# A change to a kernel

A Trainium2 kernel in Tile. Each change is traced through the code before it is run; then its result is given, and at the end why.

## The inputs

From the reference program:

~~~python
D_MODEL = 2048
BATCH = 1
SEQ = 512
DEPTH = 1
D_HGRN = D_MODEL // 2
HGRN_HEAD_DIM = 128
HGRN_HEADS = D_HGRN // HGRN_HEAD_DIM
D_CONV = D_MODEL - D_HGRN
D_MIX = D_HGRN + D_CONV
CONV_WIDTH = 3
CHUNK = 64
D_FF = -(-8 * D_MODEL // (3 * 256)) * 256
EPS = 1e-6
SPLIT_SIZES = (D_HGRN, D_HGRN, D_HGRN, D_HGRN, D_HGRN, D_CONV, D_CONV, D_CONV)
D_IN_PROJ = sum(SPLIT_SIZES)
SPLIT_OFFSETS = [int(o) for o in np.cumsum(SPLIT_SIZES)[:-1]]
kernel_name = "bidir_hgrn2_shortconv_hybrid"
_drawn_inputs = setup_inputs
def setup_inputs(seed: int = 0) -> dict:
    key = jax.random.key(seed)
    ks = jax.random.split(key, 12)
    f32 = jnp.float32
    nrm = lambda k, shape, fan_in: jax.random.normal(k, shape, f32) * (fan_in ** -0.5)
    return {
        "x": jax.random.normal(ks[0], (BATCH, SEQ, D_MODEL), f32),
        "attn_norm_w": 1.0 + 0.02 * jax.random.normal(ks[1], (DEPTH, D_MODEL), f32),
        "w_in": nrm(ks[2], (DEPTH, D_MODEL, D_IN_PROJ), D_MODEL),
        "lb_fwd": 0.1 * jax.random.normal(ks[3], (DEPTH, D_HGRN), f32),
        "lb_bwd": 0.1 * jax.random.normal(ks[4], (DEPTH, D_HGRN), f32),
        "hgrn_norm_w": 1.0 + 0.02 * jax.random.normal(ks[5], (DEPTH, D_HGRN), f32),
        "conv_w": nrm(ks[6], (DEPTH, CONV_WIDTH, D_CONV), CONV_WIDTH),
        "w_out": nrm(ks[7], (DEPTH, D_MIX, D_MODEL), D_MIX),
        "ffn_norm_w": 1.0 + 0.02 * jax.random.normal(ks[8], (DEPTH, D_MODEL), f32),
        "w_gate_up": nrm(ks[9], (DEPTH, D_MODEL, 2 * D_FF), D_MODEL),
        "w_down": nrm(ks[10], (DEPTH, D_FF, D_MODEL), D_FF),
        "final_norm_w": 1.0 + 0.02 * jax.random.normal(ks[11], (D_MODEL,), f32),
    }
def setup_inputs(seed=0):
    import zlib
    import numpy as np
    out = dict(_drawn_inputs(seed))
    spreads = {}
    factors = {'hgrn_norm_w': 7.588, 'ffn_norm_w': 4.744, 'final_norm_w': 2.903}
    for name, (base, spread) in spreads.items():
        noise = np.random.default_rng([zlib.crc32(name.encode()), seed]).standard_normal(out[name].shape)
        drawn = base * np.exp(spread * noise) if base else spread * noise
        out[name] = __import__('jax').numpy.asarray(drawn.astype(out[name].dtype))
    for name, factor in factors.items():
        out[name] = (out[name] * factor).astype(out[name].dtype)
    return out
~~~

## The kernel

This version passes the check below. Parts that the changes do not touch are left out, as marked.

~~~python
import math
from contextlib import ExitStack
import concourse.bass as bass
import concourse.tile as tile
from concourse import mybir
F32 = mybir.dt.float32
F32R = mybir.dt.float32r
I32 = mybir.dt.int32
AF = mybir.ActivationFunctionType
ALU = mybir.AluOpType
PSUM = bass.MemoryType.PSUM
DRAM = bass.MemoryType.DRAM
P = 128
T = 512
DM = 2048
# ... lines 16 to 21 stand in the diff
H = T // 2
QW = 8 * P
NJ = [8, 8, 6]
PDELAY, PRATE = 4, 4
PLAIN = [(), (1, 2, 4), (), ()]
RAWB, HLB = 4, 5
SPN, TPN, HPN = 39, 9, 19
C_ATT, C_LBF, C_LBB, C_HN, C_CV, C_FFN, C_FIN = 0, 16, 24, 32, 40, 64, 80
NSM = 96
def vap(t, off, dims):
    a = t[:]
    return bass.AP(a.tensor, a.offset + off, [list(a.ap[0])] + [list(d) for d in dims])
class K:
    def __init__(self, ctx, tc):
        self.tc, self.nc, self.ctx = tc, tc.nc, ctx
        self.n = 0
        self.const = self.pool(ctx, "const", 1)
        self.wp = self.pool(ctx, "wp", 3)
        self.dp = self.pool(ctx, "dp", 1, DRAM)
    def pool(self, ctx, name, bufs, space=None, **kw):
        if space is not None:
            kw["space"] = space
        return ctx.enter_context(self.tc.tile_pool(name=name, bufs=bufs, **kw))
    def nm(self, s):
        self.n += 1
        return f"{s}_{self.n}"
    def slot(self, dt=F32, pool=None):
        return (pool or self.tp).tile([P, T], dt, tag="s", name=self.nm("s"))
    def bank(self, tag):
        return self.ps.tile([P, T], F32, tag=tag, name=self.nm(tag), bufs=self.banks[tag])
    def constants(self, small):
# ... lines 53 to 58 left out
        self.sm = c.tile([P, NSM], F32, name="sm")
        nc.scalar.dma_start(out=self.sm, in_=small)
        self.ones = c.tile([P, P], F32, name="ones")
# ... lines 62 to 90 left out
        rs = pool.tile([P, 16], F32, name="lb_r")
# ... lines 92 to 98 left out
    def sub(self, out, a, b):
        self.nc.vector.tensor_tensor(out=out, in0=a, in1=b, op=ALU.subtract)
    def add(self, out, a, b):
        self.nc.vector.tensor_tensor(out=out, in0=a, in1=b, op=ALU.add)
    def mul(self, out, a, b):
        self.nc.vector.tensor_tensor(out=out, in0=a, in1=b, op=ALU.mult)
    def split(self, hi, lo, src):
        self.nc.scalar.copy(hi, src)
        self.sub(lo, src, hi.bitcast(F32))
    def split_scaled(self, hi, lo, src, w):
        self.nc.scalar.activation(hi, src, AF.Copy, scale=w)
        self.nc.vector.scalar_tensor_tensor(out=lo, in0=src, scalar=w, in1=hi.bitcast(F32),
                                            op0=ALU.mult, op1=ALU.subtract)
    def hl(self, src, w=None, pool=None):
        pool = pool or self.sp
        hi, lo = self.slot(F32R, pool), self.slot(F32R, pool)
        if w is None:
            self.split(hi, lo, src)
        else:
            self.split_scaled(hi, lo, src, w)
        return hi, lo
    def load(self, dram, n=DM, pieces=1):
        raw = self.wp.tile([P, DM], F32, tag="raw", name=self.nm("raw"), bufs=RAWB)
        c = n // pieces
        for i in range(pieces):
            s = slice(i * c, (i + 1) * c)
            self.nc.sync.dma_start(out=raw[:, s], in_=dram[:, s])
        return raw
    def wsplit(self, src, n=QW, pieces=1):
        hi = self.wp.tile([P, QW], F32R, tag="hi", name=self.nm("hi"), bufs=HLB)
        lo = self.wp.tile([P, QW], F32R, tag="lo", name=self.nm("lo"), bufs=HLB)
        c = n // pieces
        for i in range(pieces):
            s = slice(i * c, (i + 1) * c)
            self.split(hi[:, s], lo[:, s], src[:, s])
        return hi, lo
    def weights(self, dram, n=DM, pieces=1):
        raw = self.load(dram, n, pieces)
        p = max(1, pieces * QW // n)
        return [self.wsplit(raw[:, c:min(c + QW, n)], min(QW, n - c), p) for c in range(0, n, QW)]
    def mm3(self, out, ahi, alo, bhi, blo, start, stop, **kw):
        mm = self.nc.tensor.matmul
# ... lines 141 to 172 stand in the diff
        if over is not None:
            nc.vector.reciprocal(out=ms[:, :g], in_=over[:, :g])
            self.mul(rc[:, :g], rc[:, :g], ms[:, :g])
        fill(2)
        diag = self.slot()
        nc.vector.tensor_tensor(
            out=vap(diag, 0, [[P, g], [1, P]]), in0=vap(self.ident, 0, [[0, g], [1, P]]),
            in1=vap(rc, 0, [[1, g], [0, P]]), op=ALU.mult)
        yield
        pb = self.bank("m")
        nc.tensor.matmul(pb[:, :tn], self.ones, diag[:, :tn], start=True, stop=True)
        yield rc, pb
    def stationary(self, Kt, B):
        kc = self.slot()
        self.nc.scalar.copy(vap(kc, 0, [[2 * B, T // (2 * B)], [B, 2], [1, B]]),
                            vap(Kt, 0, [[2 * B, T // (2 * B)], [T + B, 2], [1, B]]))
        return kc
    def recurrence(self, q, Kt, T1, V, res):
        nc = self.nc
        rp = self.rp
# ... lines 193 to 209 left out
        for lb in range(9):
            B = 1 << lb
            if B < P:
                ps = self.bank("r")
# ... lines 214 to 224 left out
            else:
                for d in range(2):
                    ps = self.bank("r")
# ... lines 228 to 246 left out
                Tn = rp.tile([P, 2, n // 2], F32, tag=f"T{n // 2}", name=self.nm("T"))
# ... lines 248 to 250 left out
                                          vap(ps, 0, [[P, 4], [1, P]]))
            else:
                nc.scalar.copy(vap(A, P, [[1280, 2], [384, 2], [1, P]]),
                               vap(ps, 0, [[256, 2], [128, 2], [1, P]]))
            yield
        yield "free"
        po = self.bank("r")
        for s in range(4):
            nc.tensor.matmul(po, V[s], A[:, s, :], start=(s == 0), stop=(s == 3))
        res.append(po)
def body(tc, xT, small, wi, wp, wo, wg, wd, out):
    with ExitStack() as ctx:
        k = K(ctx, tc)
        k.constants(small)
        k.sp = k.pool(ctx, "sp", SPN)
        k.tp = k.pool(ctx, "tp", TPN)
        k.ps = k.pool(ctx, "ps", 1, PSUM)
        k.banks = {"g": 4, "r": 3, "m": 1}
# ... lines 269 to 304 stand in the diff
        if pending:
            got = next(pending[0], "end")
# ... lines 307 to 322 stand in the diff
            k.mm3(outs[t], hT[kt][0][:, s], hT[kt][1][:, s], hi[:, e], lo[:, e],
                  kt == 0, kt == KT - 1)
# ... lines 325 to 383 stand in the diff
        nc.scalar.activation(sq, o, AF.Square)
        yield
        for r in k.rstd_steps(sq, P):
# ... lines 387 to 403 stand in the diff
        free.clear()
# ... lines 405 to 411 stand in the diff
            nc.vector.tensor_scalar(out=T1[:, d, :], in0=T1[:, d, :],
                                    scalar1=k.omlb[:, c:c + 1], scalar2=k.lb[:, c:c + 1],
# ... lines 414 to 457 stand in the diff
    def form(name, j, src):
        p = [p for p in FORMS if FORMS[p] == name][0]
        if p in PLAIN[0]:
            nc.sync.dma_start(out=fd[spilled.index(name), j, :, :H], in_=src)
            return
        f = k.slot(F32R, k.sp)
        k.split(f[:, :H], f[:, H:], src)
        if name in spilled:
# ... lines 466 to 472 stand in the diff
    for i in range(KT):
        j = i // 2
        e = j + 8 * (i % 2)
        ws = k.weights(wo[e])
        xs = k.slot()
        nc.sync.dma_start(out=xs, in_=xT[e])
        ps = k.gemm(ws, mhl)
        x1 = k.slot()
        k.add(x1, ps, xs)
        nc.sync.dma_start(out=x1d[e], in_=x1)
        if i == 0:
            total = k.slot()
            nc.scalar.activation(total, x1, AF.Square)
            rc, pb = next(steps)
            S = k.slot(pool=k.sp)
            nc.scalar.copy(S, pb)
        else:
            nc.scalar.activation(xs, x1, AF.Square)
# ... lines 491 to 495 left out
        if i % 2:
            b11, b12 = X[0][:, :H], X[0][:, H:]
            b21, b22 = X[1][:, :H], X[1][:, H:]
# ... lines 499 to 509 left out
    return F, k.rstd_steps(total, DM, over=rc)
ORDER = (1, 2, 4, 5, 6, 3, 7)
FORMS = {1: "b11", 2: "b21", 4: "t4", 5: "t1", 6: "t2", 3: "b22", 7: "t3"}
class Unit:
    def __init__(self, k, rows, F, dma=False, nj=8):
        self.k, self.rows, self.F, self.dma, self.nj = k, rows, F, dma, nj
    def load(self, row):
        n = self.nj * P
        r = self.k.load(self.rows[row], 2 * n)
        if row == 0:
            self.a11, self.a12 = r[:, :n], r[:, n:2 * n]
        else:
            self.a21, self.a22 = r[:, :n], r[:, n:2 * n]
            if self.dma:
                self.sum(self.a21, self.a22)
# ... lines 525 to 539 left out
    def wsplit(self, p):
        k, n = self.k, self.nj * P
        self.sums(p)
        src = getattr(self, {1: "a11", 2: "a12", 4: "a22", 5: "a21", 6: "a11", 3: "a12", 7: "a22"}[p])
        hi = k.wp.tile([P, QW], F32R, tag="hi", name=k.nm("hi"), bufs=HLB)[:, :n]
        k.nc.scalar.copy(hi, src)
        yield
        lo = k.wp.tile([P, QW], F32R, tag="lo", name=k.nm("lo"), bufs=HLB)[:, :n]
        k.sub(lo, src, hi.bitcast(F32))
        yield hi, lo
    def product(self, p, w):
        k = self.k
        bank = {1: "b", 2: "a", 3: "d", 4: "e", 5: "d", 6: "b", 7: "b"}[p]
        start = p in (1, 2, 4, 5)
        stop = p in (2, 3, 4, 7)
        if start:
            setattr(self, bank, k.bank("g" if bank in "bd" else "r"))
        ps = getattr(self, bank)
        for j in range(self.nj):
            s = slice(j * P, (j + 1) * P)
            bh, bl = self.F[FORMS[p], j]
            k.mm3(ps[:, :H], w[0][:, s], w[1][:, s], bh, bl, start and j == 0,
                  stop and j == self.nj - 1, skip_group_check=True)
    def post(self, p):
        k = self.k
        copy = k.nc.scalar.copy
        if p == 1:
            self.g, self.v = k.slot(), k.slot()
        g, v = self.g, self.v
        if p == 1:
            copy(g[:, :H], self.b[:, :H])
        elif p == 2:
            k.add(g[:, :H], g[:, :H], self.a[:, :H])
        elif p == 5:
            copy(v[:, :H], self.d[:, :H])
        elif p == 6:
            copy(g[:, H:], self.b[:, :H])
        elif p == 3:
            k.add(g[:, H:], g[:, H:], self.d[:, :H])
            self.s = k.slot()
        elif p == 7:
            copy(v[:, H:], self.b[:, :H])
    def lower(self):
        k, s, v = self.k, self.s, self.v
# ... lines 584 to 589 stand in the diff
        k, g = self.k, self.g
        if p == 3:
            k.mul(g, g, rho)
            k.nc.scalar.activation(self.s, g, AF.Sigmoid)
        elif p == 7:
            k.mul(g, g, rho)
            k.mul(g, g, self.s)
            k.mul(g, g, self.lower())
            done(g)
class Down(Unit):
    def post(self, p, add0, add1):
        super().post(p)
        if p == 7:
            for out, t in ((add0, self.g), (add1, self.lower())):
                self.k.nc.gpsimd.dma_start(out=out, in_=t, accum_op=ALU.add)
class Last(Unit):
    def post(self, p, x, y, done):
        k = self.k
        copy = k.nc.scalar.copy
# ... lines 609 to 628 left out
class Final(Last):
    order = (1, 2, 4, 6, 7, 5, 3)
    def sums(self, p):
# ... lines 632 to 637 left out
    def post(self, p, x, y, done):
        k = self.k
        copy = k.nc.scalar.copy
        lo, hi = slice(0, H), slice(H, T)
        if p == 1:
            copy(y[0][:, lo], self.b[:, :H])
            k.add(x[0][:, lo], x[0][:, lo], y[0][:, lo])
        elif p == 2:
            k.add(y[0][:, lo], x[0][:, lo], self.a[:, :H])
            done(y[0], lo)
        elif p == 4:
            k.add(x[1][:, lo], x[1][:, lo], self.e[:, :H])
        elif p == 6:
            k.add(x[0][:, hi], x[0][:, hi], self.b[:, :H])
        elif p == 7:
            k.add(y[1][:, lo], x[1][:, lo], self.b[:, :H])
            done(y[1], lo)
            k.add(x[1][:, hi], x[1][:, hi], self.b[:, :H])
        elif p == 5:
            k.add(y[1][:, hi], x[1][:, hi], self.d[:, :H])
            done(y[1], hi)
# ... lines 659 to 664 stand in the diff
    order = [16 * b + j + nj * i for b, nj in enumerate(NJ) for j in range(nj) for i in range(2)]
    later = []
    first = []
    rho = []
    def form(b, j, name, src, op=None, *ab):
        if op:
            op(src, *ab)
        i = list(FORMS.values()).index(name)
        if list(FORMS)[i] in PLAIN[1 + b]:
            nc.sync.dma_start(out=hfd[b, j, i, :, :H], in_=src)
            return
        f = k.slot(F32R)
        nc.scalar.copy(f[:, :H], src)
        yield
        k.sub(f[:, H:], src, f[:, :H].bitcast(F32))
        nc.sync.dma_start(out=hfd[b, j, i], in_=f.bitcast(F32))
    def forms(b, j, h0, h1):
        b11, b12, b21, b22 = h0[:, :H], h0[:, H:], h1[:, :H], h1[:, H:]
        before = None
        for args in (("b11", b11), ("b21", b21), ("b22", b22), ("t1", b11, k.sub, b12, b11),
                     ("t3", b12, k.sub, b22, b12), ("t2", b22, k.sub, b11, b22),
                     ("t4", b21, k.add, b21, b22)):
            now = form(b, j, *args)
            next(now, None)
            if before:
                next(before, None)
            before = now
            yield
        next(before, None)
    def done(n):
        def put(g):
            if n % 2 == 0:
                first.append(g)
            else:
                later.append(forms(n // 16, (n % 16) // 2, first.pop(), g))
        return put
    x, y = {}, {}
    sums = []
    def square(t, c):
        sq = k.slot()[:, c]
# ... lines 705 to 710 left out
    def finish(c, end):
        rs = k.rstd_steps(sums[0][:, c], DM, H, fill=fill)
        next(rs)
        yield
        _, pb = next(rs)
        if not end:
            R = k.slot()[:, :H]
# ... lines 718 to 733 left out
    def fill(n):
        for _ in range(n):
            if fin:
                next(fin[0], None)
    fin = []
    F = [F, {}, {}, {}]
    make = []
    for n in range(FT):
        f = order[n]
        make.append((lambda f=f, n=n: GateUp(k, (wg[f], wg[FT + f]), F[0], n > 3),
                     lambda u, p, n=n: u.post(p, rho[0] if rho else None, done(n))))
    for b in range(2):
        c = slice(b * DM, (b + 1) * DM)
        for d in range(8):
            make.append((lambda b=b, c=c, d=d: Down(k, (wd[d, :, c], wd[d + 8, :, c]), F[1 + b]),
                         lambda u, p, d=d: u.post(p, x1d[d], x1d[d + 8])))
    c = slice(2 * DM, DFF)
    for d in range(8):
        kind = Last if d < 6 else Final
        make.append((lambda d=d, kind=kind: kind(k, (wd[d, :, c], wd[d + 8, :, c]), F[3], d > 1, NJ[2]),
# ... lines 754 to 802 stand in the diff
        nj = 8 if phase == 0 else NJ[phase - 1]
        for j in range(nj):
            f = k.slot(F32R, pool=k.hp if p in (5, 6) or p == 3 and nj == 8 and j < HPN - 16 else k.sp)
            i = list(FORMS).index(p)
            src = fd[i - 3, j] if phase == 0 else hfd[phase - 1, j, i]
            if p in PLAIN[phase]:
                nc.sync.dma_start(out=f[:, H:].bitcast(F32), in_=src[:, :H])
                plain.append((step + PDELAY, f))
            else:
                nc.sync.dma_start(out=f.bitcast(F32), in_=src)
            F[phase][FORMS[p], j] = (f[:, :H], f[:, H:])
    def splits_due(i):
        while halves:
            f = halves.pop(0)
            k.sub(f[:, H:], f[:, H:].bitcast(F32), f[:, :H].bitcast(F32))
        while plain and plain[0][0] <= i and len(halves) < PRATE:
# ... lines 819 to 839 stand in the diff
        if i == len(steps) - 3:
            while later:
                work()
            f = finish(slice(0, H), False)
            next(f)
# ... lines 845 to 851 stand in the diff
            _, pb = next(rsteps)
            rho.append(k.slot(pool=k.sp))
# ... lines 854 to 862 stand in the diff
    next(end)
    fill(3)
    next(end)
    fill(KT)
    for _ in end:
        pass
    assert not wait
def layout(x, attn_norm_w, w_in, lb_fwd, lb_bwd, hgrn_norm_w, conv_w, w_out, ffn_norm_w,
           w_gate_up, w_down, final_norm_w):
    import numpy as np
    c = np.ascontiguousarray
    cols = lambda v: np.asarray(v).reshape(-1, P).T
    x, w_in, w_out = np.asarray(x), np.asarray(w_in)[0], np.asarray(w_out)[0]
    wgu, wdn = np.asarray(w_gate_up)[0], np.asarray(w_down)[0]
    conv = np.asarray(conv_w)[0].reshape(3, 8, P).transpose(2, 1, 0).reshape(P, 24)
# ... lines 878 to 888 stand in the diff
        "xT": c(x[0].T).reshape(KT, P, T),
        "small": c(small),
        "wi": c(wi),
        "wp": c(wp),
        "wo": c(w_out.reshape(KT, P, KT, P).transpose(2, 1, 0, 3).reshape(KT, P, DM)),
        "wg": c(wgu.reshape(KT, P, 2 * FT, P).transpose(2, 1, 0, 3).reshape(2 * FT, P, DM)),
        "wd": c(wdn.reshape(FT, P, KT, P).transpose(2, 1, 0, 3).reshape(KT, P, DFF)),
    }
def kernel(**inputs):
    import numpy as np
    import concourse.bacc as _bacc
    from concourse.bass_utils import run_bass_kernel_spmd as _run
    arrays = layout(**inputs)
    nc = _bacc.Bacc("TRN2", target_bir_lowering=False, num_devices=1)
    args = [nc.dram_tensor(n, a.shape, mybir.dt.from_np(a.dtype), kind="ExternalInput").ap()
            for n, a in arrays.items()]
    args.append(nc.dram_tensor("outT", (KT, P, T), F32, kind="ExternalOutput").ap())
# ... lines 906 to 910 left out
~~~

## The check

Each version is built for the chip and then run in the instruction-level simulator with its race detector on. The run must end, and the outputs must be finite and agree with the reference within bounds. A version can fail by a data race, a semaphore race, a deadlock, NaN or inf, wrong values, a read of memory that it has not written, or a refusal by the build. The simulator fills memory that was never written with NaN and refuses most reads of bytes that still belong to an earlier tile. Tile gives a tile its slot at its first write; tiles of one tag take their slots in the order in which the code first writes them, while other ready work may be reordered; a deadlock over slots is found when the kernel is built.

## Change 1, to the kernel above

~~~diff
--- before.py
+++ after.py
@@ -16,6 +16,7 @@
 KT = DM // P
 NH = 8
 NCV = 8
+CG = 3
 DFF = 5632
 FT = DFF // P
 EPS = 1e-6
@@ -141,32 +142,32 @@
         mm(out, ahi, bhi, start=start, stop=False, **kw)
         mm(out, ahi, blo, start=False, stop=False, **kw)
         mm(out, alo, bhi, start=False, stop=stop, **kw)
-    def gemm(self, ws, act, t0=0, tn=T, tick=None):
+    def gemm(self, ws, act, tick=None):
         ps = self.bank("g")
         n = len(act)
-        for k in range(n):
+        for i, (k, (ah, al)) in enumerate(act):
             hi, lo = ws[k // 8]
             s = slice((k % 8) * P, (k % 8 + 1) * P)
-            ah, al = act[k]
-            self.mm3(ps[:, :tn], hi[:, s], lo[:, s], ah[:, t0:t0 + tn], al[:, t0:t0 + tn],
-                     k == 0, k == n - 1)
-            if tick and k in (3, 7, 11, 15):
+            self.mm3(ps, hi[:, s], lo[:, s], ah, al, i == 0, i == n - 1)
+            if tick and i in (3, 7, 11, 15):
                 tick()
         return ps
-    def rstd(self, sq, n, tn=T):
-        for r in self.rstd_steps(sq, n, tn):
-            pass
-        return r
-    def rstd_steps(self, sq, n, tn=T, over=None, fill=lambda n: None):
+    def rstd_steps(self, sq, n, tn=T, plus=None, over=None, fill=lambda n: None):
         nc = self.nc
         g = tn // P
         ps = self.bank("m")
         for i in range(g):
             nc.tensor.matmul(ps[:, i:i + 1], sq[:, i * P:(i + 1) * P], self.ones[:, 0:1],
                              start=True, stop=True)
+        yield from self.rstd_sums(ps, n, tn, plus, over, fill)
+    def rstd_sums(self, ps, n, tn=T, plus=None, over=None, fill=lambda n: None):
+        nc = self.nc
+        g = tn // P
         ms = self.const.tile([P, 4], F32, tag="rs_ms", name=self.nm("ms"), bufs=2)
         fill(3)
-        nc.vector.tensor_scalar(out=ms[:, :g], in0=ps[:, :g], scalar1=1.0 / n, scalar2=EPS,
+        if plus is not None:
+            self.add(ms, ps[:, :g], plus)
+        nc.vector.tensor_scalar(out=ms[:, :g], in0=ps[:, :g] if plus is None else ms, scalar1=1.0 / n, scalar2=EPS,
                                 op0=ALU.mult, op1=ALU.add)
         rc = self.const.tile([P, 4], F32, tag="rs_rc", name=self.nm("rc"), bufs=2)
         nc.gpsimd.tensor_tensor(out=rc[:, :g], in0=ms[:, :g], in1=self.mhalf[:, :g], op=ALU.pow)
@@ -269,36 +270,178 @@
         x1d = k.dp.tile([KT, P, T], F32, name="x1d")
         fd = k.dp.tile([4, 8, P, T], F32, name="fd")
         md = k.dp.tile([KT, P, T], F32, name="md")
+        gd = k.dp.tile([NH, P, T], F32, name="gd")
+        vd = k.dp.tile([4, P, 256], F32, name="vd")
         hfd = k.dp.tile([3, 8, 7, P, T], F32, name="hfd")
-        with tc.manual_schedule(engines={mybir.EngineType.PE}):
-            mhl, ssum = mixer(k, ctx, xT, wi, wp, md)
-        forms, rho = out_proj(k, xT, mhl, ssum, wo, x1d, fd)
         E = mybir.EngineType
-        with tc.manual_schedule(engines={E.PE, E.DVE, E.Activation}):
+        by_hand = {E.PE, E.DVE, E.Activation}
+        k.R = k.slot(pool=k.sp)
+        k.rk = k.const.tile([P, 4], F32, name="rk")
+        k.xsum = k.const.tile([P, 4], F32, name="xsum")
+        k.ssum = k.slot(pool=k.sp)
+        with ExitStack() as hctx:
+            k.hp = k.pool(hctx, "hp0", HPN)
+            with tc.manual_schedule(engines={E.PE}):
+                hT, F, sums = start(k, xT, wi, vd)
+            with tc.manual_schedule(engines=by_hand):
+                ws = stream(k, F, sums, wp, gd, md)
+        with tc.manual_schedule(engines={E.PE}):
+            mhl = heads(k, ctx, hT, ws, wi, wp, gd, vd, md)
+        forms, rho = out_proj(k, xT, mhl, wo, x1d, fd)
+        with tc.manual_schedule(engines=by_hand):
             ffn(k, forms, fd, rho, wg, wd, hfd, x1d, out)
-def mixer(k, ctx, xT, wi, wp, md):
+def start(k, xT, wi, vd):
     nc = k.nc
-    rctx = ExitStack()
-    k.rp = k.pool(rctx, "rp", 1)
-    k.rec_constants(k.rp)
-    sm = k.sm
-    col = lambda i: sm[:, i:i + 1]
-    hT = []
+    col = lambda i: k.sm[:, i:i + 1]
+    neg = k.const.tile([P, 8], F32, name="neg")
+    nc.vector.tensor_scalar_mul(out=neg, in0=k.sm[:, C_ATT + 8:C_ATT + 16], scalar1=-1.0)
+    hT, F = {}, {}
     raw = [k.wp.tile([P, DM], F32, tag="raw", name=k.nm("raw"), bufs=RAWB) for _ in range(2)]
-    w0 = []
-    for kt in range(KT):
-        xs = k.slot()
-        nc.sync.dma_start(out=xs, in_=xT[kt])
+    w = [[k.wp.tile([P, QW], F32R, tag=t, name=k.nm(t), bufs=HLB) for t in ("hi", "lo")]
+         for _ in range(4)]
+    pss = [k.bank(t) for t in "rrrg"]
+    sums = k.bank("m")
+    squares = []
+    def columns():
+        sq = squares.pop(0)
+        for i in range(4):
+            nc.tensor.matmul(sums[:, i:i + 1], sq[:, i * P:(i + 1) * P], k.ones[:, 0:1],
+                             start=columns.n == 0, stop=columns.n == 63, skip_group_check=True)
+            columns.n += 1
+    columns.n = 0
+    def form(name, j, src):
+        f = k.slot(F32R, k.hp if len(F) < HPN else k.sp)
+        k.split(f[:, :H], f[:, H:], src)
+        F[name, j] = f[:, :H], f[:, H:]
+    def forms(j, xa, xb):
+        w = col(C_ATT + 8 + j)
+        stt = nc.vector.scalar_tensor_tensor
+        b11, b12, b21, b22 = xa[:, :H], xa[:, H:], xb[:, :H], xb[:, H:]
+        nc.scalar.activation(xa, xa, AF.Copy, scale=col(C_ATT + j))
+        k.sub(b11, b12, b11)
+        form("t1", j, b11)
+        stt(out=b12, in0=b22, scalar=w, in1=b12, op0=ALU.mult, op1=ALU.subtract)
+        form("t3", j, b12)
+        stt(out=b22, in0=b22, scalar=neg[:, j:j + 1], in1=b11, op0=ALU.mult, op1=ALU.add)
+        form("t2", j, b22)
+        stt(out=b21, in0=b21, scalar=w, in1=b22, op0=ALU.mult, op1=ALU.add)
+        form("t4", j, b21)
+    xs = {}
+    order = [j + 8 * i for j in range(8) for i in range(2)]
+    for n, kt in enumerate(order):
+        x = xs[kt] = k.slot()
+        nc.sync.dma_start(out=x, in_=xT[kt])
+        q = kt // 4
         if kt % 2 == 0:
             j = kt // 2
             s = slice((j % 4) * T, (j % 4 + 1) * T)
             nc.sync.dma_start(out=raw[j // 4][:, s], in_=wi[0, j // 4, :, s])
-        hT.append(k.hl(xs, col(C_ATT + kt)))
+        hT[kt] = k.hl(x, col(C_ATT + kt))
         if kt % 2 == 0:
-            if kt % 4 == 0:
-                w0.append([k.wp.tile([P, QW], F32R, tag=t, name=k.nm(t), bufs=HLB) for t in ("hi", "lo")])
             d = slice((j % 2) * T, (j % 2 + 1) * T)
-            k.split(w0[-1][0][:, d], w0[-1][1][:, d], raw[j // 4][:, s])
+            k.split(w[q][0][:, d], w[q][1][:, d], raw[j // 4][:, s])
+        sq = k.slot()
+        nc.scalar.activation(sq, x, AF.Square)
+        squares.append(sq)
+        e = slice((kt % 4) * 256, (kt % 4 + 1) * 256)
+        for t in range(4):
+            s = slice(t * P, (t + 1) * P)
+            k.mm3(pss[t][:, :256], hT[kt][0][:, s], hT[kt][1][:, s], w[q][0][:, e], w[q][1][:, e],
+                  n == 0, n == KT - 1)
+        if n > 1:
+            columns()
+        if n % 2:
+            forms(n // 2, xs[kt - 8], xs[kt])
+    while squares:
+        columns()
+    for t in range(4):
+        if t % 2 == 0:
+            v = k.slot()
+        h = v[:, (t % 2) * 256:(t % 2 + 1) * 256]
+        nc.scalar.copy(h, pss[t][:, :256])
+        nc.sync.dma_start(out=vd[t], in_=h)
+    for j in range(8):
+        F["b11", j] = [a[:, :H] for a in hT[j]]
+        F["b21", j] = [a[:, :H] for a in hT[j + 8]]
+        F["b22", j] = [a[:, H:] for a in hT[j + 8]]
+    return hT, F, sums
+def conv(k, j, u, y):
+    w = [k.sm[:, C_CV + 3 * j + i:C_CV + 3 * j + i + 1] for i in range(3)]
+    k.nc.vector.tensor_scalar_mul(out=y, in0=u, scalar1=w[1])
+    for a, c, i in ((y[:, 1:], u[:, :T - 1], 0), (y[:, :T - 1], u[:, 1:], 2)):
+        yield
+        k.nc.vector.scalar_tensor_tensor(out=a, in0=c, scalar=w[i], in1=a, op0=ALU.mult, op1=ALU.add)
+def stream(k, F, sums, wp, gd, md):
+    nc = k.nc
+    L = HLB - 1
+    later = []
+    u, y = {}, {}
+    first = []
+    def gate(h, z):
+        s = k.slot()
+        nc.scalar.activation(s, z, AF.Sigmoid)
+        yield
+        k.mul(z, z, s)
+        nc.sync.dma_start(out=gd[h], in_=z)
+    def taps(j, h):
+        k.mul(u[j], u[j], h)
+        yield
+        y[j] = h
+        yield from conv(k, j, u.pop(j), h)
+    def gated(j, b):
+        m = y.pop(j)
+        k.mul(m, m, b)
+        nc.sync.dma_start(out=md[8 + j], in_=m)
+        yield
+        nc.scalar.activation(b, m, AF.Square)
+        yield
+        if first:
+            k.add(k.ssum, k.ssum, b)
+        else:
+            nc.vector.tensor_copy(out=k.ssum, in_=b)
+            first.append(j)
+    make = []
+    def unit(rows, done):
+        make.append((lambda n=len(make): Proj(k, [wp[r] for r in rows], F, n > 1),
+                     lambda unit, p: unit.post(p, done)))
+    for c in range(CG):
+        js = 2 * c, 2 * c + 1
+        unit([33 + 3 * j for j in js], lambda i, z, js=js: u.update({js[i]: z}))
+        unit([34 + 3 * j for j in js], lambda i, z, js=js: later.append(taps(js[i], z)))
+        unit([32 + 3 * j for j in js], lambda i, z, js=js: later.append(gated(js[i], z)))
+        for g in [(0,), (1,), (2, 3)][c]:
+            unit([24 + 2 * g + i for i in range(2)],
+                 lambda i, z, g=g: later.append(gate(2 * g + i, z)))
+    s = Stream(k, make, [], len(make))
+    rs = k.rstd_sums(sums, DM)
+    nc.vector.tensor_copy(out=k.xsum, in_=sums[:, :4])
+    next(rs)
+    ws = []
+    for i in s.run(L):
+        if later:
+            if next(later[0], "end") == "end":
+                later.pop(0)
+        if i == 3:
+            rc, pb = next(rs)
+            nc.scalar.copy(k.R, pb)
+            nc.vector.tensor_copy(out=k.rk, in_=rc)
+        if i in (len(s.steps) - 4, len(s.steps) - 2):
+            if not ws:
+                raw = k.load(wp[0])
+            c = len(ws) * QW
+            ws.append(k.wsplit(raw[:, c:c + QW]))
+    while later:
+        if next(later[0], "end") == "end":
+            later.pop(0)
+    return ws
+def heads(k, ctx, hT, w0, wi, wp, gd, vd, md):
+    nc = k.nc
+    rctx = ExitStack()
+    k.rp = k.pool(rctx, "rp", 1, reuse_waits="tile")
+    k.rec_constants(k.rp)
+    col = lambda i: k.sm[:, i:i + 1]
+    R, rk, ssum = k.R, k.rk, k.ssum
+    act = list(hT.items())
     pending = []
     free = []
     def tick():
@@ -307,16 +450,10 @@
             if got == "end":
                 pending.pop(0)
             free.append(got)
-    def values_mm(w, first):
-        if first:
-            pss = [k.bank(t) for t in "rrrg"]
-            order = [(kt, t) for kt in range(KT) for t in range(4)]
-        else:
-            two = [k.bank("g") for _ in range(2)]
-            pss = [two[t // 2] for t in range(4)]
-            order = [(kt, t) for t in range(4) for kt in range(KT)]
-        outs = [pss[t][:, o:o + 256] for t in range(4) for o in [0 if first else (t % 2) * 256]]
-        for i, (kt, t) in enumerate(order):
+    def values_mm(w):
+        two = [k.bank("g") for _ in range(2)]
+        outs = [two[t // 2][:, (t % 2) * 256:(t % 2 + 1) * 256] for t in range(4)]
+        for i, (kt, t) in enumerate((kt, t) for t in range(4) for kt in range(KT)):
             hi, lo = w[kt // 4]
             e = slice((kt % 4) * 256, (kt % 4 + 1) * 256)
             s = slice(t * P, (t + 1) * P)
@@ -325,59 +462,51 @@
             if i % 8 == 7:
                 tick()
         return outs
-    def values(pss):
+    def values(srcs):
         vs = []
-        for t in range(4):
+        for t, src in enumerate(srcs):
             v = k.rp.tile([P, 256], F32, tag="v", name=k.nm("v"), bufs=8)
-            nc.scalar.activation(v, pss[t], AF.Copy, scale=rk[:, t:t + 1])
+            nc.scalar.activation(v, src, AF.Copy, scale=rk[:, t:t + 1])
             vs.append(v)
         return vs
     def proj_mm(i):
-        return k.gemm(k.weights(wp[i]), hT, tick=tick)
+        return k.gemm(w0 if i == 0 else k.weights(wp[i]), act, tick=tick)
     def evac(ps, pool=None):
         z = k.slot(pool=pool)
         k.mul(z, ps, R)
         return z
     def proj(i, pool=None):
         return evac(proj_mm(i), pool)
-    psv = values_mm(w0, True)
-    ps0 = [proj_mm(0)]
-    ssum = k.slot(pool=k.sp)
-    for kt in range(KT):
-        xs = k.slot()
-        nc.sync.dma_start(out=xs, in_=xT[kt])
-        if kt == 0:
-            nc.scalar.activation(ssum, xs, AF.Square)
-        else:
-            nc.scalar.activation(xs, xs, AF.Square)
-            k.add(ssum, ssum, xs)
-    ps0.append(proj_mm(1))
-    rcol, rps = k.rstd(ssum, DM)
-    R = k.slot(pool=k.sp)
-    nc.scalar.copy(R, rps)
-    rk = k.rp.tile([P, 4], F32, name="rk")
-    nc.vector.tensor_copy(out=rk, in_=rcol)
-    V = values(psv)
+    stored = []
+    for t in range(4):
+        v = k.rp.tile([P, 256], F32, tag="v", name=k.nm("v"), bufs=8)
+        nc.sync.dma_start(out=v, in_=vd[t])
+        stored.append(v)
+    V = values(stored)
     mixed = {}
     mhl = []
-    def again(i):
+    order = [*range(7), *range(8, 8 + 2 * CG), 7, *range(8 + 2 * CG, KT)]
+    def again():
+        i = order[len(mhl)]
         if i in mixed:
             m = mixed[i]
         else:
             m = k.slot()
             nc.sync.dma_start(out=m, in_=md[i])
-        return k.hl(m, pool=k.hp if i < 9 else None)
+        mhl.append((i, k.hl(m, pool=k.hp if len(mhl) < 9 else None)))
     def keep(i, m):
         sq = k.slot()
         nc.scalar.activation(sq, m, AF.Square)
         k.add(ssum, ssum, sq)
-        if i >= KT - 2:
+        if i in order[-2:]:
             mixed[i] = m
         else:
             nc.sync.dma_start(out=md[i], in_=m)
-    def head_rest(h, q, Kt, T1, vs, get_gt):
+    def head_rest(h, q, Kt, T1, vs):
         res = []
         yield from k.recurrence(q, Kt, T1, vs, res)
+        g = k.slot()
+        nc.sync.dma_start(out=g, in_=gd[h])
         o = k.slot()
         nc.scalar.copy(o, res[0])
         sq = k.slot()
@@ -387,17 +516,17 @@
             if r is None:
                 yield
         k.mul(o, o, r[1])
-        nc.vector.scalar_tensor_tensor(out=o, in0=o, scalar=col(C_HN + h), in1=get_gt[0],
+        nc.vector.scalar_tensor_tensor(out=o, in0=o, scalar=col(C_HN + h), in1=g,
                                        op0=ALU.mult, op1=ALU.mult)
         keep(h, o)
     for h in range(NH):
         hh = (h % 2) * P
         vs = [v[:, hh:hh + P] for v in V]
-        q = evac(ps0[0], k.sp) if h == 0 else proj(4 * h, k.sp)
+        q = proj(3 * h, k.sp)
         s = k.slot()
         nc.scalar.activation(s, q, AF.Sigmoid)
         k.mul(q, q, s)
-        z0 = evac(ps0[1]) if h == 0 else proj(4 * h + 1)
+        z0 = proj(3 * h + 1)
         if h:
             while "free" not in free:
                 tick()
@@ -405,7 +534,7 @@
         Kt = k.rp.tile([P, 2, T], F32, tag="K", name=k.nm("K"))
         T1 = k.rp.tile([P, 2, T], F32, tag="T512", name=k.nm("T1"))
         for d in range(2):
-            z = z0 if d == 0 else proj(4 * h + 2)
+            z = z0 if d == 0 else proj(3 * h + 2)
             c = d * 8 + h
             nc.scalar.activation(T1[:, d, :], z, AF.Sigmoid)
             nc.scalar.activation(Kt[:, d, :], z, AF.Sigmoid, scale=-1.0)
@@ -414,44 +543,32 @@
                                     op0=ALU.mult, op1=ALU.add)
             nc.vector.tensor_scalar_mul(out=Kt[:, d, :], in0=Kt[:, d, :],
                                         scalar1=k.omlb[:, c:c + 1])
-        gt = []
-        pending.append(head_rest(h, q, Kt, T1, vs, gt))
+        pending.append(head_rest(h, q, Kt, T1, vs))
         if len(pending) == 1:
             tick()
-        g = proj(4 * h + 3, k.sp)
-        s = k.slot()
-        nc.scalar.activation(s, g, AF.Sigmoid)
-        k.mul(g, g, s)
-        gt.append(g)
         if h % 2 == 1 and h < NH - 1:
             w = [x for j in range(2) for x in k.weights(wi[(h + 1) // 2, j])]
-            V = values(values_mm(w, False))
-    for j in range(NCV):
+            V = values(values_mm(w))
+    for j in range(2 * CG, NCV):
         b = proj(32 + 3 * j)
         cg = proj(32 + 3 * j + 1)
-        hc = proj(32 + 3 * j + 2)
-        u = k.slot()
-        k.mul(u, cg, hc)
-        w = [col(C_CV + 3 * j + i) for i in range(3)]
-        y = k.slot(pool=k.sp if 8 + j >= KT - 2 else None)
-        nc.vector.tensor_scalar_mul(out=y, in0=u, scalar1=w[1])
-        for a, c, i in ((y[:, 1:], u[:, :T - 1], 0), (y[:, :T - 1], u[:, 1:], 2)):
-            nc.vector.scalar_tensor_tensor(out=a, in0=c, scalar=w[i], in1=a,
-                                           op0=ALU.mult, op1=ALU.add)
-        k.mul(y, y, b)
-        keep(8 + j, y)
-        if j == 1:
+        if j == NCV - 1:
             while pending:
                 tick()
             rctx.close()
             k.hp = k.pool(ctx, "hp", HPN, reuse_waits="tile")
-        if j >= 1:
-            while len(mhl) < min(9, 2 * j):
-                mhl.append(again(len(mhl)))
+        hc = proj(32 + 3 * j + 2)
+        u = k.slot()
+        k.mul(u, cg, hc)
+        y = k.slot(pool=k.sp if j == NCV - 1 else None)
+        for _ in conv(k, j, u, y):
+            pass
+        k.mul(y, y, b)
+        keep(8 + j, y)
     while len(mhl) < KT:
-        mhl.append(again(len(mhl)))
-    return mhl, ssum
-def out_proj(k, xT, mhl, ssum, wo, x1d, fd):
+        again()
+    return mhl
+def out_proj(k, xT, mhl, wo, x1d, fd):
     nc = k.nc
     F = {}
     spilled = ["t1", "t2", "b22", "t3"]
@@ -466,7 +583,7 @@
             nc.sync.dma_start(out=fd[spilled.index(name), j], in_=f.bitcast(F32))
         else:
             F[name, j] = (f[:, :H], f[:, H:])
-    steps = k.rstd_steps(ssum, DM)
+    steps = k.rstd_steps(k.ssum, DM, plus=k.xsum)
     next(steps)
     X = {}
     total = None
@@ -584,6 +701,17 @@
         k.add(s[:, H:], v[:, H:], v[:, :H])
         k.add(s[:, :H], v[:, H:], self.e[:, :H])
         return s
+class Proj(Unit):
+    def post(self, p, done):
+        super().post(p)
+        k = self.k
+        if p == 3:
+            k.mul(self.g, self.g, k.R)
+            done(0, self.g)
+        elif p == 7:
+            s = self.lower()
+            k.mul(s, s, k.R)
+            done(1, s)
 class GateUp(Unit):
     def post(self, p, rho, done):
         super().post(p)
@@ -659,6 +787,56 @@
         elif p == 3:
             k.add(y[0][:, hi], x[0][:, hi], self.d[:, :H])
             done(y[0], hi)
+class Stream:
+    def __init__(self, k, make, zipped, last, begin=None):
+        self.k, self.make, self.last, self.begin = k, make, last, begin
+        self.units, self.splits, self.ws = {}, {}, {}
+        steps = self.steps = []
+        rest = []
+        n = 0
+        while n < len(make):
+            group = [n, n + 1] if n in zipped else [n]
+            s = [(m, p) for p in (ORDER if n < last else Final.order) for m in group]
+            if len(group) == 1:
+                steps += s[:2] + rest + s[2:5]
+                rest = s[5:]
+            else:
+                steps += rest + s
+                rest = []
+            n += len(group)
+        steps += rest
+        for n in range(2):
+            for row in range(2):
+                self.load(n, row)
+    def load(self, n, row):
+        if row == 0:
+            self.units[n] = self.make[n][0]()
+        self.units[n].load(row)
+    def wsplit(self, i):
+        if 0 < i <= len(self.steps):
+            n, p = self.steps[i - 1]
+            self.ws[i - 1] = next(self.splits.pop(i - 1))
+            if p in (3, 7) and n < len(self.make) - 2:
+                self.load(n + 2, p // 7)
+        if i < len(self.steps):
+            n, p = self.steps[i]
+            if self.begin:
+                self.begin(n, p)
+            self.splits[i] = self.units[n].wsplit(p)
+            next(self.splits[i])
+    def post(self, i):
+        n, p = self.steps[i]
+        self.make[n][1](self.units[n], p)
+    def run(self, L):
+        for i in range(L):
+            self.wsplit(i)
+        for i, (n, p) in enumerate(self.steps):
+            self.wsplit(i + L)
+            if i:
+                self.post(i - 1)
+            yield i
+            self.units[n].product(p, self.ws.pop(i))
+        self.post(i)
 def ffn(k, F, fd, rsteps, wg, wd, hfd, x1d, out):
     nc = k.nc
     L = HLB - 1
@@ -754,49 +932,21 @@
                      lambda u, p, d=d: u.post(p, x[d], y[d], lambda t, c: later.append(square(t, c)))))
     ends = [FT - 1, FT + 7, FT + 15]
     zipped = [0] + [n for e in ends for n in (e - 1, e + 1)] + [len(make) - 2]
-    steps = []
-    rest = []
-    n = 0
-    while n < len(make):
-        group = [n, n + 1] if n in zipped else [n]
-        s = [(m, p) for p in (ORDER if n < len(make) - 2 else Final.order) for m in group]
-        if len(group) == 1:
-            steps += s[:2] + rest + s[2:5]
-            rest = s[5:]
-        else:
-            steps += rest + s
-            rest = []
-        n += len(group)
-    steps += rest
+    def begin(n, p):
+        d = n - ends[2] - 1
+        if d >= 0 and p == 1:
+            y[d] = [k.slot(pool=k.hp if d < 3 else k.sp if d < 7 or e == d else None)
+                    for e in (d, d + 8)]
+            x[d] = [k.slot() for e in (d, d + 8)]
+            for i in range(2):
+                nc.sync.dma_start(out=x[d][i], in_=x1d[d + 8 * i])
+    s = Stream(k, make, zipped, len(make) - 2, begin)
+    steps = s.steps
     def work():
         if later:
             if next(later[0], "end") == "end":
                 later.pop(0)
-    units = {}
-    splits = {}
     wait = []
-    ws = {}
-    def load(n, row):
-        if row == 0:
-            units[n] = make[n][0]()
-        units[n].load(row)
-    def wsplit(i):
-        if 0 < i <= len(steps):
-            n, p = steps[i - 1]
-            ws[i - 1] = next(splits.pop(i - 1))
-            if p in (3, 7) and n < len(make) - 2:
-                load(n + 2, p // 7)
-        if i < len(steps):
-            n, p = steps[i]
-            d = n - ends[2] - 1
-            if d >= 0 and p == 1:
-                y[d] = [k.slot(pool=k.hp if d < 3 else k.sp if d < 7 or e == d else None)
-                        for e in (d, d + 8)]
-                x[d] = [k.slot() for e in (d, d + 8)]
-                for i2 in range(2):
-                    nc.sync.dma_start(out=x[d][i2], in_=x1d[d + 8 * i2])
-            splits[i] = units[n].wsplit(p)
-            next(splits[i])
     plain = []
     halves = []
     def reload(phase, p, step):
@@ -819,21 +969,14 @@
             f = plain.pop(0)[1]
             nc.scalar.copy(f[:, :H], f[:, H:].bitcast(F32))
             halves.append(f)
-    def post(i):
-        n, p = steps[i]
-        make[n][1](units[n], p)
     quiet = steps.index((ends[0] + 1, 1))
-    for n in range(2):
-        for row in range(2):
-            load(n, row)
     for p in ORDER[3:]:
         reload(0, p, -PDELAY)
-    for i in range(L):
-        wsplit(i)
-    for i, (n, p) in enumerate(steps):
-        wsplit(i + L)
+    for i in s.run(L):
+        n, p = steps[i]
         if i:
-            post(i - 1)
+            while wait and wait[0][0] < i:
+                reload(*wait.pop(0)[1:], i - 1)
         if not 0 <= i - quiet < 6:
             work()
         splits_due(i)
@@ -845,7 +988,6 @@
             fin.append(f)
         elif i > len(steps) - 3:
             fill(1 if i < len(steps) - 1 else 4)
-        units[n].product(p, ws.pop(i))
         if i == 2:
             next(rsteps)
         if i == 5:
@@ -854,9 +996,6 @@
             nc.scalar.copy(rho[0], pb)
         if n in ends:
             wait.append((i + (2 if p in (5, 6, 3) else 0), ends.index(n) + 1, p))
-        while wait and wait[0][0] <= i:
-            reload(*wait.pop(0)[1:], i)
-    post(len(steps) - 1)
     while later:
         work()
     end = finish(slice(H, T), True)
@@ -878,11 +1017,8 @@
     small = np.concatenate([cols(attn_norm_w), cols(lb_fwd), cols(lb_bwd), cols(hgrn_norm_w), conv,
                             cols(ffn_norm_w), cols(final_norm_w)], axis=1)
     win = w_in.reshape(KT, P, 64, P)
-    order = []
-    for h in range(NH):
-        order += [h, 8 + h, 16 + h, 32 + h]
-    for j in range(NCV):
-        order += [40 + j, 48 + j, 56 + j]
+    order = [t for h in range(NH) for t in (h, 8 + h, 16 + h)] + [*range(32, 40)]
+    order += [t for j in range(NCV) for t in (40 + j, 48 + j, 56 + j)]
     wp = win[:, :, order, :].transpose(2, 1, 0, 3).reshape(56, P, DM)
     wi = w_in[:, 3072:4096].reshape(2, 8, P, 4, 256).transpose(3, 0, 2, 1, 4).reshape(4, 2, P, DM)
     return {
~~~

### Trace

1. The diff, in order.
   - `CG = 3` is new.
   - `gemm` takes (index, pair) lists. `rstd_steps` is split, and `rstd_sums` gains `plus`.
   - `body` adds the DRAM tiles `gd` and `vd`, the tiles `k.R` and `k.ssum` in pool `sp`, and `rk` and `xsum` in `const`. It adds a pool `hp0` of HPN slots, then calls `start`, `stream`, `heads`.
   - `start` replaces the head of `mixer`. It uses tags `raw`, `hi`, `lo`, banks r, r, r, g and m, `hT` in `sp`, and forms in `hp0` or `sp`.
   - `conv`, `stream` and `Proj` run gates and three pairs of conv channels through the seven-product units.
   - `heads` reads `vd` and `gd`, permutes `order`, and moves the `hp` pool to j == 7.
   - `out_proj` passes `plus=k.xsum`.
   - `Stream` collects the unit loop out of `ffn`. The `reload` drain moves to the next trip.
   - `layout` reorders the columns of `wp`.

2. `rstd_sums` with `plus`. `self.add(ms, ps[:, :g], plus)` has g = 4, so all operands are [128, 4]. One input is in PSUM and one in SBUF, which VectorE may take. The later `tensor_scalar` reads and writes `ms` in place, elementwise. `xsum` is written in `stream` by `tensor_copy(out=k.xsum, in_=sums[:, :4])` before `out_proj` reads it. This closes.

3. The bank `m` group in `start`. `columns` issues 16 × 4 = 64 matmuls. Only number 0 has `start`. Can columns 1 to 3 then add to stale data? The Trainium skill's PSUM page says that a first matmul clears the bits of the whole 2 KiB bank in the quadrants it writes. M is 128 here, so all four quadrants are cleared. Columns 1 to 3 therefore overwrite on their first touch and add on the next fifteen. The other tiles r, r, r, g are other banks. The values come out right.

4. Weights in `start`. Four pairs of `hi`/`lo` are taken out of HLB = 5. `w[q]`, with q = kt // 4, is split at even kt into halves of 512 columns, and `e` reads 256 columns. The order is 0, 8, 1, 9, ..., 7, 15. For kt = 1, `w[0]` columns 256 to 511 were written at kt = 0, since d = slice(0, 512). For kt = 9, q = 2 and kt = 8 wrote that half. Every read half is written one pair earlier.

5. Pool `sp` in `start`. `slot` makes every tile with tag `s`, so the pool has SPN = 39 slots. Who holds them? `hT[kt] = k.hl(x, col(C_ATT + kt))` passes no pool, so `hl` takes `self.sp` for both `hi` and `lo`. That is 2 slots per trip and 32 over the 16 trips. `hT` is returned, and `heads` makes `act = list(hT.items())` and multiplies by it up to the last `proj`. So no `hT` slot is freed inside `start` or `stream`.

6. Forms. `forms` calls `form` four times per pair (t1, t3, t2, t4), and each call takes one [128, 512] slot. `form` chooses `k.hp if len(F) < HPN else k.sp`, and HPN is 19. The b11, b21 and b22 entries join `F` only after the loop, so `len(F)` counts forms alone. There are 8 × 4 = 32 forms: 19 in `hp0` and 13 in `sp`. `F` is handed to `Proj` units in `stream`, so each form tile lives until its last product there.

7. The run by hand of slots first written in `sp`, counted at the end of a trip. `k.R` and `k.ssum` are first written only in `stream`, so they hold nothing yet.
   - n = 1: hT 4, forms 0 in `sp` (4 in `hp0`).
   - n = 9: hT 20, 20 forms made, 1 in `sp`; total 21.
   - n = 11: hT 24, 24 forms made, 5 in `sp`; total 29.
   - n = 13: hT 28, 28 forms made, 9 in `sp`; total 37.
   - n = 14: hT 30, total 39. The pool is full.
   - n = 15: kt = 15 asks for `hi` and `lo`, the 40th and 41st slots, and pair 7 asks for four more.
   The total need of `start` is 32 + 13 = 45 against 39. With `R` and `ssum` in `stream` it is 47.

8. Can any of the 39 be released before the 40th is written? The holders are 30 `hT` tiles and 9 forms. The forms' readers are `Proj.product` matmuls in `stream`. They come after `start` in code, and TensorE is under `manual_schedule(engines={mybir.EngineType.PE})`-style order there and in `stream` (`by_hand` includes PE). In `stream` the p = 2 product of unit 0 comes before them on that engine and reads b21, for j = 7 a view of the missing `hT[15]`. The holders of `hT` are read in `heads`, later still. The form tiles are also needed by all units of the stream, not just the first. So the 40th tile waits on work that waits on that tile.

9. Does an unseen line alter the sizes? `SPN, TPN, HPN = 39, 9, 19` is printed, `k.sp = k.pool(ctx, "sp", SPN)` is printed, and `k.hp = k.pool(hctx, "hp0", HPN)` is new and printed. As a cross check, `ffn` holds seven forms of eight, 56 tiles plus `rho`, in the same 39 + 19 = 58 slots, which fits. Here the need across both pools is 32 + 32 + 2 = 66.

10. Space. `hp0` is 19 × 2 KiB, the same as the later `hp`, beside the same `sp`, `tp` and `wp`, so that phase has the same layout as `ffn`. Growth in `const` is `neg`, `rk` and `xsum`, 64 bytes before padding. The growth is small and the full total cannot be formed, with `constants` partly left out.

11. Remaining places, briefly. `wp` rows: q, f, b at 3h to 3h + 2, gates at 24 to 31, conv from 32 in order c, g, h; `stream` and `heads` index them so. `vd[t]` and `gd[h]` are written before their readers. `order` in `heads` covers 0 to 6, 8 to 13, 7, 14, 15, each once. In `Stream.run` the post of step i - 1 still precedes the product of step i. None of these turns up a fault earlier than step 7's.

12. Forecast. The shortage of slots in `sp` is met on every schedule, at the first write of `hT[15]`, when the schedule is built. It precedes any value question. The expected failure is a deadlock over slots.

Verdict before the run: it deadlocks (chance of passing: 4 in 100).

### Result

The version deadlocked.

~~~text
DeadlockException: Deadlock detected!
Tile raw_146_831 (needed by I-832, InstDMACopy from kernel.py::126) is waiting for a slot of tag 'raw' of pool 'wp' (bufs=4); all of that tag's slots are held by raw_116_672, raw_117_674, raw_118_676, raw_119_678.
Tile s_107_612 (needed by I-614, InstActivation from kernel.py::110) is waiting for a slot of tag 's' of pool 'sp' (bufs=39); all of that tag's slots are held by s_100_579, s_101_583, s_103_588, s_104_589, s_19_118, s_20_119, s_23_141, s_24_142, s_31_180, s_32_181, s_35_204, s_36_205, s_43_246, s_44_247, s_47_273, s_48_274, s_55_316, s_56_317, s_59_340, s_60_341, s_67_382, s_68_383, s_71_409, s_72_410, s_77_447, s_79_452, s_80_453, s_83_476, s_84_477, s_86_500, s_87_504, s_88_508, s_89_512, s_91_518, s_92_519, s_95_545, s_96_546, s_98_571, s_99_575.
If the tiles on a line above must be live at the same time, raise bufs= for their tag or give some of them another tag.
  line 1042, in kernel: with tile.TileContext(nc) as tc:
~~~

## Trying a fix

Step 7 found it: the I-614 activation wants `s_107` for a late `hT` pair while 39 tiles hold `sp`; `raw_146` is queued behind the same stall. Sixteen `hT` slots are surplus in `stream`, except the b11 halves; eight slots of b12 data can be rebuilt later.

~~~diff
--- before.py
+++ after.py
@@ -287,5 +287,5 @@
                 ws = stream(k, F, sums, wp, gd, md)
         with tc.manual_schedule(engines={E.PE}):
-            mhl = heads(k, ctx, hT, ws, wi, wp, gd, vd, md)
+                mhl = heads(k, ctx, xT, hT, ws, wi, wp, gd, vd, md)
         forms, rho = out_proj(k, xT, mhl, wo, x1d, fd)
         with tc.manual_schedule(engines=by_hand):
@@ -337,5 +337,13 @@
             s = slice((j % 4) * T, (j % 4 + 1) * T)
             nc.sync.dma_start(out=raw[j // 4][:, s], in_=wi[0, j // 4, :, s])
-        hT[kt] = k.hl(x, col(C_ATT + kt))
+        if kt < 8:
+            pair = [k.slot(F32R, k.hp if len(F) < HPN else k.sp), k.slot(F32R)]
+            parts = [(f[:, :H], f[:, H:]) for f in pair]
+            for a, (hi, lo) in enumerate(parts):
+                k.split_scaled(hi, lo, x[:, a * H:(a + 1) * H], col(C_ATT + kt))
+            F["b11", kt] = parts[0]
+        else:
+            hi, lo = hT[kt] = k.hl(x, col(C_ATT + kt))
+            parts = [(hi[:, a * H:(a + 1) * H], lo[:, a * H:(a + 1) * H]) for a in range(2)]
         if kt % 2 == 0:
             d = slice((j % 2) * T, (j % 2 + 1) * T)
@@ -346,6 +354,7 @@
         e = slice((kt % 4) * 256, (kt % 4 + 1) * 256)
         for t in range(4):
-            s = slice(t * P, (t + 1) * P)
-            k.mm3(pss[t][:, :256], hT[kt][0][:, s], hT[kt][1][:, s], w[q][0][:, e], w[q][1][:, e],
+            s = slice((t % 2) * P, (t % 2 + 1) * P)
+            hi, lo = parts[t // 2]
+            k.mm3(pss[t][:, :256], hi[:, s], lo[:, s], w[q][0][:, e], w[q][1][:, e],
                   n == 0, n == KT - 1)
         if n > 1:
@@ -362,5 +371,4 @@
         nc.sync.dma_start(out=vd[t], in_=h)
     for j in range(8):
-        F["b11", j] = [a[:, :H] for a in hT[j]]
         F["b21", j] = [a[:, :H] for a in hT[j + 8]]
         F["b22", j] = [a[:, H:] for a in hT[j + 8]]
@@ -435,5 +443,5 @@
             later.pop(0)
     return ws
-def heads(k, ctx, hT, w0, wi, wp, gd, vd, md):
+def heads(k, ctx, xT, hT, w0, wi, wp, gd, vd, md):
     nc = k.nc
     rctx = ExitStack()
@@ -442,4 +450,8 @@
     col = lambda i: k.sm[:, i:i + 1]
     R, rk, ssum = k.R, k.rk, k.ssum
+    for kt in range(8):
+        x = k.slot()
+        nc.sync.dma_start(out=x, in_=xT[kt])
+        hT[kt] = k.hl(x, col(C_ATT + kt))
     act = list(hT.items())
     pending = []
~~~

Through `stream`, `sp` and `hp0` now hold 16 `hT` tiles, 8 b11 tiles, 32 forms, `k.R` and `k.ssum`: 58 of 58, with 39 of them in `sp`. The transient b12 tile makes about six live in `tp`, against 9. `heads` restores `hT` from the input, bringing `sp` to 34 before `q`. The exact fit leaves no margin, and the `const` total or a fault in the unrun unit stream could still show, but passing is likelier than not. Chance of passing: 66 in 100.

The patched version passed the check.

The run confirms the patch as a whole; it was not run on a chip, and no hunk was tested alone. It cures the shortage by splitting `hT[0]` to `hT[7]` anew in `heads`, which costs eight more reads of `xT` and repeated splits, and leaves no slot spare in `stream`. The sixteen slots called surplus are those of `hT[0]` to `hT[7]`; their b11 data still fills eight, so the patch saves eight slots, 66 down to 58. `hT[8]` to `hT[15]` must stay, since b21 and b22 are views of them.

## Why change 1 failed

A tag deadlocks when its `bufs` slots are all held by tiles whose last reads come, by data or by an engine's fixed order, only after work that needs the next tile of that tag. TensorE's order is fixed inside each region here, and in `stream` and in `heads` matmuls that read `hT[15]` themselves stand before the last reads of the forms and of `hT`, so those last reads cannot come before `hT[15]` is written. `start` sets the demand: `hT` outlives it, and `form` sends to `sp` what `hp0` cannot take. Before the change `mixer` kept `hT` in `sp` with only a few tiles beside it, and forms of the seven-product units were made in `out_proj` and `ffn`, after the last read of `hT`, so the two sets never met.

On a chip. The build stops while the instructions are being ordered, so no program exists and nothing reaches a chip.

The trace in hindsight. The forecast was right. Steps 5 to 8 decided it. Step 4 has one false sentence: "Every read half is written one pair earlier". For even kt the half is split in the same trip that reads it: kt = 0 splits columns 0 to 511 of `w[0]` and reads 0 to 255 at once; only odd kt reads a half from the pair before. Its safety conclusion is unaffected. Step 11 also misnames the conv rows: from 32 on, each channel's rows are b, cg, hc (`b = proj(32 + 3 * j)`, then + 1 and + 2), not "c, g, h"; `stream` and `heads` do index them alike, so nothing follows from it. Step 10 left the space total open over left-out lines; the patched version, with the same pools, fits. The trace did not foresee the other waiting tile, of tag `raw`.

To carry over. When a change keeps activations alive past the loop that makes them and adds derived tiles to the same tag, add up, at the fullest point, the tiles whose last reads cannot come before the next tile's first write, and compare the sum, with that next tile, with the tag's `bufs`.
